# A change to a kernel

A Trainium2 kernel in Tile. Each change is traced through the code before it is run; then its result is given, and at the end why.

## The inputs

From the reference program:

~~~python
D_MODEL = 1024
BATCH = 1
SEQ = 256
DEPTH = 2
GRID_W = 64
HEAD_DIM = 64
ROPE_THETA = 10000.0
NEG_INF = -1e30
LN_EPS = 1e-5
A_HEADS = 8
A_KV_HEADS = 2
A_WINDOW = 128
A_BLOCK = 128
B_HEADS = 8
B_KH = 8
B_KW = 16
B_QW = 16
C_HEADS = 4
C_VDIM = 2 * HEAD_DIM
C_BLOCK = 128
D_WIDTH = 512
D_BLOCKS = 8
D_CONV = 4
LRU_C = 8.0
N_BRANCH = 4
BRANCH_W = 512
PEER_HEADS = 8
PEER_KEYS = 128
PEER_N = PEER_KEYS * PEER_KEYS
PEER_QDIM = 256
PEER_TOPK = 16
PEER_CHUNK = 128
ALPHA = (2.0 * DEPTH) ** 0.25
BETA = (8.0 * DEPTH) ** -0.25
A_Q = A_HEADS * HEAD_DIM
A_KV = A_KV_HEADS * HEAD_DIM
B_QKV = B_HEADS * HEAD_DIM
C_QK = C_HEADS * 2 * HEAD_DIM
C_V = C_HEADS * C_VDIM
GATE_COLS = N_BRANCH * D_MODEL
IN_SPLITS = (A_Q, A_KV, A_KV, B_QKV, B_QKV, B_QKV, C_QK, C_QK, C_V, D_WIDTH, D_WIDTH, GATE_COLS)
IN_COLS = A_Q + 2 * A_KV + 3 * B_QKV + 2 * C_QK + C_V + 2 * D_WIDTH + GATE_COLS
kernel_name = 'hybrid_gated_encoder'
~~~

The reference program's inputs, by name, type and shape:

~~~text
x: float32 [1, 256, 1024]
c: float32 [1, 1024]
w_ada: float32 [2, 1024, 6144]
b_ada: float32 [2, 6144]
w_in: float32 [2, 1024, 8960]
b_gate: float32 [2, 4096]
a_sink: float32 [2, 8]
b_rpb: float32 [2, 8, 15, 31]
c_lambda: float32 [2, 4, 64]
c_norm_g: float32 [2, 512]
d_conv_w: float32 [2, 4, 512]
d_conv_b: float32 [2, 512]
d_wa: float32 [2, 2, 8, 64, 64]
d_ba: float32 [2, 2, 512]
d_wx: float32 [2, 2, 8, 64, 64]
d_bx: float32 [2, 2, 512]
d_lam: float32 [2, 2, 512]
w_branch: float32 [2, 4, 512, 1024]
w_out: float32 [2, 1024, 1024]
ln_g: float32 [2, 2, 1024]
ln_b: float32 [2, 2, 1024]
p_wq: float32 [2, 1024, 2048]
p_subkeys: float32 [2, 8, 2, 128, 128]
p_u: float32 [2, 16384, 1024]
p_v: float32 [2, 16384, 1024]
~~~

## The kernel

This version passes the check below. Parts that the changes do not touch are left out, as marked.

~~~python
import math
from collections import deque
from contextlib import ExitStack
from itertools import cycle
import numpy as np
import concourse.bass as bass
import concourse.tile as tile
from concourse import mybir
F32 = mybir.dt.float32
F32R = mybir.dt.float32r
BF = mybir.dt.bfloat16
F16 = mybir.dt.float16
I32 = mybir.dt.int32
U32 = mybir.dt.uint32
AF = mybir.ActivationFunctionType
OP = mybir.AluOpType
AX = mybir.AxisListType.X
DEPTH, T, D = 2, 256, 1024
NC8 = 8
ALPHA = (2.0 * DEPTH) ** 0.25
EPS = 1e-5
NEG = -1e30
NAREA = 3
NCAND = 4 * 16 + 12 * 4
LATE = 320 + DEPTH * 384
VLAST = 3
GSCALE = 4096.0
P_BADA, P_BG, P_LNG, P_LNB = 0, 96, 160, 192
P_NG, P_CW, P_CB, P_BA, P_BX, P_LAM = 224, 232, 264, 272, 288, 304
NPRM = 320
C_ID, C_PERM, C_IOTA, C_COS, C_SIN, C_MA, C_MB = 0, 128, 256, 384, 640, 896, 1152
NCST = 1216
AQ, AK, AV, BQ, BK, BV, CQ, CK, CV, DX, DG, GATE = 0, 4, 5, 6, 10, 14, 18, 22, 26, 30, 34, 38
ADA = [n for m in range(8) for n in (8 + m, m)] + list(range(16, 48))
class Background:
    def __init__(self, width):
        self.active, self.pending = [None] * width, deque()
    def add(self, make):
        self.pending.append(make)
    def step(self, lane):
        if self.active[lane] is None:
            if not self.pending:
                return None
            self.active[lane] = self.pending.popleft()(lane)
        try:
            return next(self.active[lane])
        except StopIteration:
            self.active[lane] = None
            return 0.0
    def round(self):
        return any([self.step(i) is not None for i in range(len(self.active))])
    def run(self, budget):
        while budget > 0:
            c = self.step(0)
            if c is None:
                return 0.0
            budget -= c
        return -budget
class InOrder:
    def __init__(self, tc, engine):
        self.tc, self.engine = tc, engine
    def __getattr__(self, name):
        f = getattr(self.engine, name)
        return lambda *a, **k: self.tc.keep_in_program_order(f(*a, **k))
class Job:
    def __init__(self, src=None, mm=None, post=None, func=None, pre=None):
        self.src, self.mm, self.post, self.func, self.pre = src, mm, post, func, pre
        self.ready, self.hooks, self.area, self.split = False, [], False, None
def hybrid_encoder(tc, A, stop=None, dump=None):
    nc = tc.nc
    es = ExitStack()
    with es:
        pass
        pp = es.enter_context(tc.tile_pool(name="persist", bufs=1))
        big = es.enter_context(tc.tile_pool(name="big", bufs=1))
        hp = es.enter_context(tc.tile_pool(name="hp", bufs=1))
        st = es.enter_context(tc.tile_pool(name="stream", bufs=2))
        wk = es.enter_context(tc.tile_pool(name="work", bufs=2))
        dr = es.enter_context(tc.tile_pool(name="dram", bufs=1, space=bass.MemoryType.DRAM))
        ps = es.enter_context(tc.tile_pool(name="psum", bufs=1, space=bass.MemoryType.PSUM))
        _body(tc, nc, A, pp, big, hp, st, wk, ps, dr, stop, dump)
def _body(tc, nc, A, pp, big, hp, st, wk, ps, dr, stop, dump):
    V, S, PE = nc.vector, nc.scalar, nc.tensor
    VB, SB = InOrder(tc, V), InOrder(tc, S)
    def bank(k, shape, dt=F32, name="bk"):
        return ps.tile(shape, dt, name=f"{name}{k}", tag=f"k{k}")
    prm = pp.tile([128, NPRM], F32, name="prm")
    nc.sync.dma_start(prm, A["prm"])
    xd = dr.tile([128, NC8, T], F32, name="xd")
    mods = [pp.tile([128, 48], F32, name=f"mods{l}") for l in range(DEPTH)]
    sink = pp.tile([128, 16], F32, name="sink")
    lam = pp.tile([128, DEPTH], F32, name="lamv")
    cst = pp.tile([128, 896], F32, name="cst")
    ident, perm, iota = (cst[:, o:o + 128] for o in (C_ID, C_PERM, C_IOTA))
    cos, sin = cst[:, C_COS:C_COS + T], cst[:, C_SIN:C_SIN + T]
    mska = pp.tile([128, 2, 128], BF, name="mska")
    mskb = pp.tile([128, 64], BF, name="mskb")
    idbf = pp.tile([128, 128], BF, name="idbf")
    iota16 = pp.tile([128, 128], F16, name="iota16")
    ones = pp.tile([128, 1], F32, name="ones")
    sp2 = pp.tile([128, 16], F32, name="sp2")
    spn = pp.tile([128, 16], F32, name="spn")
    hba = pp.tile([128, 32], F32, name="hba")
    hbg = pp.tile([128, 64], F32, name="hbg")
    fold = pp.tile([128, 2, 2, NC8], F32, name="fold")
    opsc = pp.tile([128, NC8], F32, name="opsc")
    state = {"left": [], "leaving": []}
    def make_cact(parts=(0, 1)):
        if 0 in parts:
            one = wk.tile([1, 128], F32, name="onerow", tag="t1k", bufs=5)
            V.memset(one, 1.0)
            state["crow"] = one, []
            for k in range(2):
                c = wk.tile([1, 512], F32, name="crow", tag=f"e{k}", bufs=1)
                th = wk.tile([1, 512], F32, name="silu", tag="pts", bufs=2)
                S.dma_start(c, A["c"][:, k * 512:(k + 1) * 512])
                S.activation(th, c, AF.Tanh, scale=0.5)
                V.scalar_tensor_tensor(c, th, 1.0, c, op0=OP.add, op1=OP.mult)
                state["crow"][1].append(c)
        if 1 in parts:
            one, cs = state["crow"]
            cact = wk.tile([128, D], F32, name="cact", tag="cx", bufs=1)
            for k in range(2):
                p = bank(4 + k, [128, 512], name="cb")
                PE.matmul(p, one, cs[k], start=True, stop=True)
                S.activation(cact[:, k * 512:(k + 1) * 512], p, AF.Copy, scale=0.5)
            state["cact"] = cact
    make_cact()
    def late_setup():
        nc.sync.dma_start(cst, A["cst"][:, :896])
        late = state["raws"][:, NAREA * D:]
        tmp = late[:, :320]
        nc.sync.dma_start(tmp, A["cst"][:, 896:])
        for t, n in ((sink, "a_sink"),):
            nc.sync.dma_start(t, bass.AP(tensor=A[n].tensor, offset=A[n].offset, ap=[[0, 128], [1, 16]]))
        V.tensor_copy(mska, tmp[:, :256].rearrange("p (a b) -> p a b", a=2))
        V.tensor_copy(mskb, tmp[:, 256:])
        V.tensor_copy(idbf, ident)
        V.tensor_copy(iota16, iota)
        V.memset(ones, 1.0)
        V.tensor_scalar(hba, prm[:, P_BA:P_BA + 32], 0.5, None, op0=OP.mult)
        V.tensor_scalar(hbg, prm[:, P_BG:P_BG + 64], 0.5, None, op0=OP.mult)
        lt = late[:, 320:320 + DEPTH * 256].rearrange("p (l a b d) -> p l a b d", l=DEPTH, a=2, b=2)
        nc.sync.dma_start(lt.rearrange("p l a b d -> p (l a b d)"),
                          bass.AP(tensor=A["c_lambda"].tensor, offset=A["c_lambda"].offset, ap=[[0, 128], [1, DEPTH * 256]]))
        d2 = late[:, 320 + DEPTH * 256:].rearrange("p (a d) -> p a d", d=64)
        V.tensor_tensor(d2, lt.rearrange("p l a b d -> p (l a) b d")[:, :, 0], lt.rearrange("p l a b d -> p (l a) b d")[:, :, 1], op=OP.mult)
        s4 = wk.tile([128, DEPTH, 2], F32, name="lams", tag="tiny")
        V.tensor_reduce(s4.rearrange("p l a -> p (l a)"), d2, AX, OP.add)
        e4 = wk.tile([128, DEPTH, 2], F32, name="lame", tag="tiny")
        S.activation(e4, s4, AF.Exp)
        for l in range(DEPTH):
            V.tensor_tensor(lam[:, l:l + 1], e4[:, l, 0:1], e4[:, l, 1:2], op=OP.subtract)
            V.tensor_scalar(lam[:, l:l + 1], lam[:, l:l + 1], 0.8 - 0.6 * math.exp(-0.3 * l), None, op0=OP.add)
        lm = prm[:, P_LAM:P_LAM + 16]
        w = wk.tile([128, 6, 16], F32, name="sp", tag="tiny")
        V.tensor_scalar(w[:, 0], lm, -1.0, None, op0=OP.mult)
        V.tensor_tensor(w[:, 1], w[:, 0], lm, op=OP.min)
        S.activation(w[:, 1], w[:, 1], AF.Exp)
        V.tensor_scalar(w[:, 2], w[:, 1], 2.0, None, op0=OP.add)
        V.reciprocal(w[:, 3], w[:, 2])
        V.tensor_tensor(w[:, 2], w[:, 1], w[:, 3], op=OP.mult)
        V.tensor_tensor(w[:, 3], w[:, 2], w[:, 2], op=OP.mult)
        V.tensor_scalar(w[:, 4], w[:, 3], 2.0 / 19, 2.0 / 17, op0=OP.mult, op1=OP.add)
        for k in (15, 13, 11, 9, 7, 5, 3, 1):
            V.tensor_tensor(w[:, 4], w[:, 4], w[:, 3], op=OP.mult)
            V.tensor_scalar(w[:, 4], w[:, 4], 2.0 / k, None, op0=OP.add)
        V.tensor_tensor(w[:, 4], w[:, 4], w[:, 2], op=OP.mult)
        V.scalar_tensor_tensor(w[:, 5], w[:, 0], 0.0, w[:, 4], op0=OP.max, op1=OP.add)
        V.tensor_scalar(sp2, w[:, 5], 2.0, None, op0=OP.mult)
        V.tensor_scalar(spn, w[:, 5], -4.0, None, op0=OP.mult)
    bgs = dict(attn=Background(2), tail=Background(1), lru=Background(1), small=Background(1), topk=Background(1))
    def drain():
        drain_small()
        drain_small()
        while any([b.round() for b in bgs.values()]):
            pass
    def drained(b):
        while b.round():
            pass
    def drain_small():
        for make in state["left"]:
            bgs["small"].add(make)
        state["left"], state["leaving"] = state["leaving"], []
        drained(bgs["small"])
    def split_hi(hi, src, scale=1.0):
        return S.activation(hi, src, AF.Copy, scale=scale)
    def split_lo(lo, src, hi):
        return V.tensor_tensor(lo, src, hi.bitcast(F32), op=OP.subtract)
    def prod(out, whi, wlo, xhi, xlo, n, start=True, stop=True):
        for c in range(n):
            PE.matmul(out, wlo(c), xhi(c), start=start and c == 0, stop=False)
            PE.matmul(out, whi(c), xlo(c), start=False, stop=False)
            PE.matmul(out, whi(c), xhi(c), start=False, stop=stop and c == n - 1)
    def ada_load(l, i, buf, k=None):
        if k is None:
            nc.sync.dma_start(buf.rearrange("p a b -> p (a b)"), A["w_ada"][l, i])
        else:
            with behind(state["load"]):
                nc.sync.dma_start(buf[:, k], A["w_ada"][l, i, :, k * D:(k + 1) * D])
    def ada_sum(l, i, buf, ks=(0, 1)):
        for k in ks:
            n = ADA[2 * i + k]
            V.tensor_tensor_reduce(out=buf[:, k], in0=buf[:, k], in1=state["cact"], scale=1.0,
                                   scalar=prm[:, P_BADA + 48 * l + n:P_BADA + 48 * l + n + 1],
                                   op0=OP.mult, op1=OP.add, accum_out=mods[l][:, n:n + 1])
    def mains(ks):
        state["banks"] = cycle(ks)
    def main_bank(shape, name):
        return bank(next(state["banks"]), shape, name=name)
    def new_chunks(name):
        return big.tile([128, 8, T], F32, name=name, tag="gB2")
    def new_areas(tag, more=0):
        state["areas"] = big.tile([128, NAREA, 2, NC8, 128], F32R, name="areas", tag="gB0")
        state["raws"] = big.tile([128, NAREA * D + more], F32, name="raws", tag=tag)
    def area_load(i, j):
        nc.sync.dma_start(state["raws"][:, i * D:(i + 1) * D], j.src)
    def area_split(i, j):
        raw = state["raws"][:, i * D:(i + 1) * D].rearrange("p (c m) -> p c m", c=NC8)
        j.split = state["areas"][:, i, 0], state["areas"][:, i, 1]
        split_hi(j.split[0], raw)
        split_lo(j.split[1], raw, j.split[0])
    def behind(*ins):
        es = ExitStack()
        for i in ins:
            es.enter_context(tc.issue_after(i.ins))
        return es
    def new_h():
        hi = hp.tile([128, NC8, T], F32R, name="hhi", tag="hhi")
        lo = hp.tile([128, NC8, T], F32R, name="hlo", tag="hlo")
        return hi, lo
    def stats(r, m, direct):
        if m == 0:
            state["ss"] = wk.tile([128, 2, T], F32, name="lnss", tag="pts", bufs=2)
            state["rs"] = [r]
            S.activation(state["ss"][:, 1], r, AF.Square)
            return
        ss = state["ss"]
        sq = wk.tile([128, T], F32, name="sq", tag="t1k", bufs=5)
        S.activation(sq, r, AF.Square)
        if m < NC8 - direct:
            V.tensor_tensor(ss[:, 0], state["rs"][0], r, op=OP.add)
            state["rs"] = [ss[:, 0]]
        else:
            state["rs"].append(r)
        state["stats_end"] = V.tensor_tensor(ss[:, 1], ss[:, 1], sq, op=OP.add)
    def rsqrt(y, hv):
        w = wk.tile([128, 2, 2], F32, name="newton", tag="newton")
        V.tensor_scalar(w[:, 0].bitcast(I32), hv.bitcast(I32), -0.5, float(0x5f3759df - 2 ** 31 - 2 ** 22), op0=OP.mult, op1=OP.add)
        for k in range(3):
            for t in range(2):
                V.scalar_tensor_tensor(w[:, 1, t:t + 1], w[:, 0, t:t + 1], w[:, 0, t:t + 1], hv[:, t:t + 1], op0=OP.mult, op1=OP.mult)
            V.scalar_tensor_tensor(w[:, 0] if k < 2 else y, w[:, 1], 1.5, w[:, 0], op0=OP.subtract, op1=OP.mult)
    def bcast_col(out, col):
        PE.transpose(out, col.to_broadcast([128, 128]), ident)
    def norm(r, emit):
        with behind(state["stats_end"]):
            split_los(split_his(nsplit + 1 + sum(j.area for j in srcs[nsplit:nsplit + NAREA])))
        stp = bank(7, [128, 2, 2], name="lnst")
        for i, xs in enumerate((state["rs"], [state["ss"][:, 1]])):
            for k, x in enumerate(xs):
                for t in range(2):
                    PE.matmul(stp[:, i, t:t + 1], x[:, t * 128:(t + 1) * 128], ones, start=i == k == t == 0, stop=k == len(xs) - 1,
                              skip_group_check=True)
        w = wk.tile([128, 4, 2], F32, name="lnw", tag="lnw")
        V.tensor_scalar(w[:, 0], stp[:, 0], -1.0 / D, None, op0=OP.mult)
        V.tensor_scalar(w[:, 1], stp[:, 1], 1.0 / D, EPS, op0=OP.mult, op1=OP.add)
        for t in range(2):
            V.scalar_tensor_tensor(w[:, 2, t:t + 1], w[:, 0, t:t + 1], w[:, 0, t:t + 1], w[:, 1, t:t + 1], op0=OP.mult, op1=OP.subtract)
        V.tensor_scalar(w[:, 3], w[:, 2], -0.5, EPS / 2, op0=OP.mult, op1=OP.max)
        rs = wk.tile([128, 2, 2], F32, name="rs", tag="rs")
        rsqrt(rs[:, 0], w[:, 3])
        V.tensor_tensor(rs[:, 1], w[:, 0], rs[:, 0], op=OP.mult)
        b = [bank(6 + i, [128, T], name="lnb") for i in range(2)]
        for i in range(2):
            for t in range(2):
                bcast_col(b[i][:, t * 128:(t + 1) * 128], rs[:, i, t:t + 1])
        for ms in ((0,), (1, 2), (3, 4), (5, 6), (7,)):
            for i, op in enumerate((OP.mult, OP.add)):
                for m in ms:
                    V.tensor_tensor(r[:, m], r[:, m], b[i], op=op)
            for m in ms:
                emit(m)
    def norm_to_h(r, hi, lo, sc, sh, g, b):
        V.tensor_scalar(fold[:, 1, 0], g, ALPHA, None, op0=OP.mult)
        V.tensor_scalar(fold[:, 1, 1], b, ALPHA, None, op0=OP.mult)
        V.tensor_scalar(opsc, sc, 1.0, None, op0=OP.add)
# ... lines 288 to 291 left out
        def emit(m):
            h = wk.tile([128, T], F32, name="hf", tag="t1k", bufs=5)
            S.activation(h, r[:, m], AF.Identity, scale=fold[:, 0, 0, m:m + 1], bias=fold[:, 0, 1, m:m + 1])
            marks["hi"] = split_hi(hi[:, m], h)
            marks["lo"] = split_lo(lo[:, m], h, hi[:, m])
# ... lines 297 to 303 left out
    def areas_of(js, before, n):
        for i, j in enumerate(js[:NAREA]):
            j.area = True
            before[n].hooks.append(lambda i=i, j=j: area_load(i, j))
            before[n + 1 + i].hooks.append(lambda i=i, j=j: area_split(i, j))
    def start_chunk(m):
        ada_sum(0, m, state["ada"][:, m])
        if m == 0:
            state["h"] = new_h()
        hi, lo = state["h"]
        x = state["x"][:, m]
        V.tensor_scalar(opsc[:, m:m + 1], mods[0][:, 8 + m:9 + m], 1.0, None, op0=OP.add)
        h = wk.tile([128, T], F32, name="hf", tag="t1k", bufs=5)
        S.activation(h, x, AF.Identity, scale=opsc[:, m:m + 1], bias=mods[0][:, m:m + 1])
        split_hi(hi[:, m], h)
        split_lo(lo[:, m], h, hi[:, m])
    def start_x():
# ... lines 321 to 324 left out
        state["ada"] = big.tile([128, 8, 2, D], F32, name="ada0", tag="gA")
# ... lines 326 to 332 left out
    def start_end():
        x = state["x"]
        S.activation(x, x, AF.Copy, scale=ALPHA)
        S.dma_start(xd, x)
    def layer(l):
        pv = lambda o, w=1: prm[:, o:o + w]
        def mix_begin():
            m = big.tile([128, 64, T], F32, name="mixA", tag="gA")
            state["m"] = m
            state["bh"] = (big.tile([128, 24, T], F32R, name="mixB0", tag="gB0"), big.tile([128, 8, T], F32R, name="mixB2", tag="gB2"))
            mains((0, 1, 5))
            mf = m.rearrange("p a b -> p (a b)")
            state["wblk"] = mf[:, 55 * 256:63 * 256].rearrange("p (k j) -> p k j", k=16)
            nc.sync.dma_start(state["wblk"], A["d_w"][l])
            state["dxp"] = mf[:, 34 * 256:34 * 256 + 4 * 260].rearrange("p (c t) -> p c t", c=4)
            V.memset(state["dxp"][:, :, 0:2], 0.0)
            V.memset(state["dxp"][:, :, 258:259], 0.0)
        def w_in_job(n, post):
            def mm(hi, lo):
                out = main_bank([128, T], name="main")
                state["out"] = out
                xh, xl = state["h"]
                prod(out, lambda c: hi[:, c], lambda c: lo[:, c], lambda c: xh[:, c], lambda c: xl[:, c], NC8)
                return out
            return Job(src=A["w_in"][l, n], mm=mm, post=post)
        def rope_post(n, slot, scale):
            def post(out):
                raw = wk.tile([128, T], F32, name="ropex", tag="t1k", bufs=5)
                S.activation(raw, out, AF.Copy, scale=scale)
                def gen(lane):
                    yield 0.0
                    rot = bank(2, [128, T], name="rot")
                    PE.matmul(rot, perm, raw, start=True, stop=True)
                    dst = state["m"][:, slot]
                    V.tensor_tensor(dst, raw, cos, op=OP.mult)
                    t2 = wk.tile([128, T], F32, name="ropet", tag="t1k", bufs=5)
                    V.tensor_tensor(t2, rot, sin, op=OP.mult)
                    V.tensor_tensor(dst, dst, t2, op=OP.add)
                state["leaving"].append(gen)
            return post
        def copy_post(slot, scale=1.0):
            def post(out):
                S.activation(state["m"][:, slot], out, AF.Copy, scale=scale)
            return post
        def v_post(dst):
            def post(out):
                raw = wk.tile([128, T], F32, name="vx", tag="t1k", bufs=5)
                S.activation(raw, out, AF.Copy)
                def gen(lane):
                    yield 0.0
                    p = bank(2, [128, 2, 128], name="vt")
                    for t in range(2):
                        PE.transpose(p[:, t], raw[:, t * 128:(t + 1) * 128], ident)
                    V.tensor_copy(dst(), p)
                state["leaving"].append(gen)
            return post
        def vdst(slot, n, k):
            def f():
                v = state["m"][:, slot:slot + n].rearrange("p a b -> p (a b)").rearrange("p (t e) -> p t e", t=2)
                return v[:, :, k * 128:(k + 1) * 128]
            return f
        def vtok(slot, n):
            return state["m"][:, slot:slot + n].rearrange("p a b -> p (a b)").rearrange("p (t e) -> p t e", t=2)
        def bchunk(a, k):
            k = 16 * a + k
            return state["bh"][0][:, k] if k < 24 else state["bh"][1][:, k - 24]
        def bsplit(src, k):
            split_hi(bchunk(0, k), src)
            split_lo(bchunk(1, k), src, bchunk(0, k))
        def to_keys(e, lane):
            pt = bank(3 + lane, [128, 2, T], name="pt")
            for t in range(2):
                for kc in range(2):
                    PE.transpose(pt[:, kc, t * 128:(t + 1) * 128], e[:, t, kc * 128:(kc + 1) * 128], ident)
            S.activation(e, pt, AF.Copy)
            return e
        def e_tile(lane, g):
            if lane == 0:
                return wk.tile([128, 2, T], F32, name="e", tag=f"e{g}", bufs=1)
            return wk.tile([128, 2, T], F32, name="e", tag="pts", bufs=2)
        def scores(s, q, k, pb, mask):
            for t in range(2):
                PE.matmul(s[:, t], q[pb:pb + 64, t * 128:(t + 1) * 128], k[pb:pb + 64], start=True, stop=mask is None)
                if mask is not None:
                    mask(s, t)
        def mask_a(s, t):
            PE.matmul(s[:, t, 128 * (1 - t):128 * (2 - t)], idbf, mska[:, t], start=False, stop=True)
        def mask_b(s, t):
            PE.matmul(s[:, t].rearrange("p (a b) -> p a b", a=4), idbf, mskb[:, None, :].to_broadcast([128, 4, 64]), start=False, stop=True)
        def pair(lane, branch, c):
# ... lines 423 to 425 left out
            for g in range(2):
# ... lines 427 to 437 left out
                w = wk.tile([128, 5, 2], F32, name="aw", tag=f"aw{lane}", bufs=2)
                e = e_tile(lane, g)
                if branch == 0:
                    V.tensor_reduce(w[:, 0], s, AX, OP.max)
                    V.tensor_scalar(w[:, 1], w[:, 0], sink[:, 8 * l + h:8 * l + h + 1], -1.0, op0=OP.max, op1=OP.mult)
                    for t in range(2):
                        S.activation(e[:, t], s[:, t], AF.Exp, bias=w[:, 1, t:t + 1], accum_out=w[:, 2, t:t + 1])
                    S.activation(w[:, 3], w[:, 1], AF.Exp, bias=sink[:, 8 * l + h:8 * l + h + 1])
                else:
                    for t in range(2):
                        V.tensor_tensor_reduce(out=e[:, t], in0=s[:, t], in1=state["bias"][:, t, h], scale=1.0, scalar=-3e38,
                                               op0=OP.add, op1=OP.max, accum_out=w[:, 0, t:t + 1])
                    V.tensor_scalar(w[:, 1], w[:, 0], -1.0, None, op0=OP.mult)
                    for t in range(2):
                        S.activation(e[:, t], e[:, t], AF.Exp, bias=w[:, 1, t:t + 1], accum_out=w[:, 2, t:t + 1])
                yield 1.0
                if branch == 0:
                    V.tensor_tensor(w[:, 2], w[:, 2], w[:, 3], op=OP.add)
                V.reciprocal(w[:, 4], w[:, 2])
                for t in range(2):
                    V.tensor_scalar(e[:, t], e[:, t], w[:, 4, t:t + 1], None, op0=OP.mult)
                yield 0.6
                yield 0.0
                pts.append(to_keys(e, lane))
                yield 0.9
            for kc in range(2):
                for g in range(2):
                    PE.matmul(o[64 * g:64 * g + 64], vsl[g](kc), pts[g][:, kc], start=kc == 0, stop=kc == 1)
            bsplit(o, 4 * branch + c)
        def load_bias():
            b = state["m"][:, 39:55].rearrange("p a b -> p (a b)").rearrange("p (t h k) -> p t h k", h=8, t=2)
            state["bias"] = b
            for t in range(2):
                nc.sync.dma_start(b[:, t].rearrange("p h k -> p (h k)"), A["rpb"][l, t])
        def head_c(lane, c):
            m = state["m"]
            e = []
            w = wk.tile([128, 2, 5, 2], F32, name="cw", tag="cw", bufs=2)
            for g in range(2):
                s = bank(3 + g, [128, 2, T], name="s")
                scores(s, m[:, 13 + c], m[:, 17 + c], 64 * g, None)
                V.tensor_reduce(w[:, g, 0], s, AX, OP.max)
                V.tensor_scalar(w[:, g, 1], w[:, g, 0], -1.0, None, op0=OP.mult)
                e.append(e_tile(c % 2, g))
                for t in range(2):
                    S.activation(e[g][:, t], s[:, t], AF.Exp, bias=w[:, g, 1, t:t + 1], accum_out=w[:, g, 2, t:t + 1])
            yield 1.8
            V.reciprocal(w[:, :, 4], w[:, :, 2])
            V.tensor_scalar(w[:, 1, 4], w[:, 1, 4], lam[:, l:l + 1], -1.0, op0=OP.mult, op1=OP.mult)
            for t in range(2):
                V.tensor_scalar(e[1][:, t], e[1][:, t], w[:, 1, 4, t:t + 1], None, op0=OP.mult)
                V.scalar_tensor_tensor(e[0][:, t], e[0][:, t], w[:, 0, 4, t:t + 1], e[1][:, t], op0=OP.mult, op1=OP.add)
# ... lines 490 to 492 left out
            def tail(lane):
                yield 0.0
                o = bank(6 + c % 2, [128, T], name="oc")
                for kc in range(2):
                    PE.matmul(o, vtok(26, 4)[:, kc, 128 * c:128 * c + 128], pts[:, kc], start=kc == 0, stop=kc == 1)
                od = m[:, 13 + c]
                S.activation(od, o, AF.Copy)
                sq = wk.tile([128, T], F32, name="sqc", tag="t1k", bufs=5)
                S.activation(sq, o, AF.Square)
                yield 0.7
                stc = bank(2, [128, 2], name="stc")
                for t in range(2):
                    PE.matmul(stc[:, t:t + 1], sq[:, t * 128:(t + 1) * 128], ones, start=True, stop=True)
                ms = wk.tile([128, 2, 2], F32, name="msc", tag="cms", bufs=2)
                V.tensor_scalar(ms[:, 0], stc, 0.5 / 128, EPS / 2, op0=OP.mult, op1=OP.add)
# ... lines 508 to 513 left out
                ng = wk.tile([128, 1], F32, name="ngc", tag="cng", bufs=2)
# ... lines 515 to 560 left out
        jobs.append(Job(func=mix_begin))
        first = len(jobs)
        for c in range(4):
            def dxpost(out, c=c):
                S.activation(state["dxp"][:, c, 2:2 + T], out, AF.Copy)
# ... lines 566 to 568 left out
        jobs.append(Job(func=lambda: bgs["lru"].add(lru)))
# ... lines 570 to 573 left out
        def a_ready():
            for c in range(4):
                bgs["attn"].add(lambda lane, c=c: pair(lane, 0, c))
# ... lines 577 to 587 left out
                def b_ready():
                    drained(bgs["lru"])
                    load_bias()
                    for c in range(4):
                        bgs["attn"].add(lambda lane, c=c: pair(lane, 1, c))
# ... lines 593 to 597 left out
        begin_areas.append([j for j in jobs[first:] if j.src is not None])
        def gate_post(k):
            def post(out):
                S.activation(state["gt"][:, k], out, AF.Tanh, scale=0.5, bias=hbg[:, 32 * l + k:32 * l + k + 1])
            return post
        def gates_begin():
            state["gt"] = big.tile([128, 32, T], F32, name="mixG", tag="gB1")
        jobs.append(Job(func=gates_begin))
# ... lines 606 to 608 left out
                def c_ready():
                    drained(bgs["attn"])
                    def heads(lane):
                        for c in range(4):
                            yield from head_c(lane, c)
                            yield 0.0
                    bgs["attn"].add(heads)
                jobs.append(Job(func=c_ready))
        def merge_begin():
            drain()
            state["mx"] = new_h()
            state["r"] = state["m"][:, 5:13]
            nc.sync.dma_start(state["r"], xd)
        jobs.append(Job(func=merge_begin))
        def branch_job(m, half):
            def mm(hi, lo):
                out = main_bank([128, 2, T], name="main")
                for b in range(2):
                    o = 4 * (2 * half + b)
                    prod(out[:, b], lambda c: hi[:, 4 * b + c], lambda c: lo[:, 4 * b + c],
                         lambda c: bchunk(0, o + c), lambda c: bchunk(1, o + c), 4)
                return out
            def post(out):
                gt = state["gt"].rearrange("p (b m) t -> p b m t", m=NC8)[:, 2 * half:2 * half + 2, m]
                tag = "pts" if half else f"e{m % 2}"
                t = wk.tile([128, 2, T], F32, name="gm", tag=tag, bufs=2 if half else 1)
                V.scalar_tensor_tensor(t, gt, 1.0, out, op0=OP.add, op1=OP.mult)
                if half == 0:
                    state["acc"] = t
                else:
                    V.tensor_tensor(t, t, state["acc"], op=OP.add)
                    acc = wk.tile([128, T], F32, name="gacc", tag="t1k", bufs=5)
                    V.tensor_tensor(acc, t[:, 0], t[:, 1], op=OP.add)
                    xh, xl = state["mx"]
                    split_hi(xh[:, m], acc, scale=0.5)
                    V.scalar_tensor_tensor(xl[:, m], acc, 0.5, xh[:, m].bitcast(F32), op0=OP.mult, op1=OP.subtract)
# ... lines 645 to 648 left out
        def stage(i):
            buf = state["m"][:, 55:63].rearrange("p (a b) c -> p a (b c)", a=2)
            ada_load(l, 8 + i // 2, buf, i % 2)
        def staged(i):
            buf = state["m"][:, 55:63].rearrange("p (a b) c -> p a (b c)", a=2)
            ada_sum(l, 8 + i // 2, buf, (i % 2,))
# ... lines 655 to 658 left out
        def out_begin():
            new_areas("gB1")
            sk = new_chunks("subk").rearrange("p a (b c) -> p (a b) c", b=2)
            nc.sync.dma_start(sk, A["subk"][l])
            state["sk"] = sk
        def out_job(m):
            def mm(hi, lo):
                out = main_bank([128, T], name="main")
                xh, xl = state["mx"]
                prod(out, lambda c: hi[:, c], lambda c: lo[:, c], lambda c: xh[:, c], lambda c: xl[:, c], NC8)
                return out
            def post(out):
                r = state["r"][:, m]
                V.scalar_tensor_tensor(r, out, mods[l][:, 16 + m:17 + m], r, op0=OP.mult, op1=OP.add)
                stats(r, m, 1)
            return Job(src=A["w_out"][l, m], mm=mm, post=post)
# ... lines 675 to 680 left out
        def ln1():
            state["h"] = new_h()
            hi, lo = state["h"]
            norm_to_h(state["r"], hi, lo, mods[l][:, 32:40], mods[l][:, 24:32],
                      pv(P_LNG + 16 * l, 8), pv(P_LNB + 16 * l, 8))
        jobs.append(Job(func=ln1))
        def peer_begin():
            mains((0, 1, 5))
            state["GA"] = big.tile([128, 64, T], F32, name="GA", tag="gA")
            tk = big.tile([128, 8192], F32, name="topk", tag="gB1")
            o = 0
            def take(shape, dt=F32):
                nonlocal o
                n = int(np.prod(shape))
                a = tk[:, o:o + n]
                o += n
                if dt != F32:
                    a = a.bitcast(dt)
                if len(shape) == 2:
                    return a.rearrange("p (a b) -> p a b", a=shape[0])
                if len(shape) == 3:
                    return a.rearrange("p (a b c) -> p a b c", a=shape[0], b=shape[1])
                return a
# ... lines 704 to 715 left out
            ijg = wk.tile([128, 4, T, 2], F16, name="ijg", tag="cx", bufs=1)
# ... lines 717 to 721 left out
        jobs.append(Job(func=peer_begin))
        def top16(sets):
            for val, vals, idx, rep in sets:
                VB.max(vals[:, 0:8], val)
            for val, vals, idx, rep in sets:
                VB.match_replace(rep, vals[:, 0:8], val, -3e38)
            for val, vals, idx, rep in sets:
                VB.max(vals[:, 8:16], rep)
            for val, vals, idx, rep in sets:
                VB.max_index(idx[:, 0:8], vals[:, 0:8], val)
            for val, vals, idx, rep in sets:
                VB.max_index(idx[:, 8:16], vals[:, 8:16], rep)
        def scores_gen(k, q):
            def gen(lane):
                tk = state["tk"]
                yield 0.0
                sp = bank(2, [128, 2, 128], name="ssc")
                for t in range(2):
                    PE.matmul(sp[:, t], q[:, t * 128:(t + 1) * 128], state["sk"][:, k], start=True, stop=True)
                s = tk["s"][k]
                S.activation(s, sp, AF.Copy)
                def top(lane):
                    top16([(s[:, t], tk["sv"][t][:, k], tk["si"][:, 16 * t + k], tk["rep"][t]) for t in range(2)])
                    yield 2.05
                bgs["topk"].add(top)
            return gen
        def select_gen():
# ... lines 749 to 777 left out
            sm = wk.tile([128, 2, 16], F32, name="gsum", tag="tiny")
# ... lines 779 to 810 left out
        def slots(lo, hi):
            out = []
            for a, b, key in ((0, 64, "GA"), (64, 88, "GB0"), (88, 96, "GB2"), (96, 128, "GB1")):
                x, y = max(a, lo), min(b, hi)
                if x < y:
                    out.append(state[key][:, x - a:y - a])
            return out
        def weights_gen():
            NB = 4
# ... lines 820 to 822 left out
            def onehots(t0):
                a = wk.tile([128, 2, NB, 128], F16, name="oha", tag=f"e{t0 // NB % 2}", bufs=1)
                b = wk.tile([128, NB, 128], F16, name="ohb", tag="pts", bufs=2)
                V.tensor_tensor(view(a[:, 0]), cols, per_token("iT", t0), op=OP.is_equal)
                V.tensor_tensor(view(b), cols, per_token("jT", t0), op=OP.is_equal)
                V.tensor_tensor(view(a[:, 1]), view(a[:, 0]), per_token("gL", t0), op=OP.mult)
                V.tensor_tensor(view(a[:, 0]), view(a[:, 0]), per_token("gH", t0), op=OP.mult)
                return a, b
            state["GB0"] = big.tile([128, 24, T], F32, name="GB0", tag="gB0")
            state["GB2"] = big.tile([128, 8, T], F32, name="GB2", tag="gB2")
            state["GB1"] = big.tile([128, 32, T], F32, name="GB1", tag="gB1")
# ... lines 834 to 860 left out
        def topk_all(lane):
            yield from select_gen()
            yield from weights_gen()
        def wq_job(k):
            def mm(hi, lo):
                out = main_bank([128, T], name="main")
                xh, xl = state["h"]
                prod(out, lambda c: hi[:, c], lambda c: lo[:, c], lambda c: xh[:, c], lambda c: xl[:, c], NC8)
                return out
            def post(out):
                q = wk.tile([128, T], F32, name="qf", tag="t1k", bufs=5)
                S.activation(q, out, AF.Copy)
                state["leaving"].append(scores_gen(k, q))
                if k == 15:
                    drain_small()
                    drain_small()
                    bgs["topk"].add(topk_all)
# ... lines 878 to 881 left out
        def u_job(j):
            def mm(hi, lo):
                out = main_bank([128, T], name="main")
                xh, xl = state["h"]
                prod(out, lambda c: hi[:, c], lambda c: lo[:, c], lambda c: xh[:, c], lambda c: xl[:, c], NC8)
                return out
            def post(out):
                while j >= 64 and state["GB0"] is None:
                    bgs["topk"].step(0)
                dst = slots(j, j + 1)[0][:, 0]
                n = state["tok"]
                if n:
                    t = wk.tile([128, T], F32, name="gel", tag="t1k", bufs=5)
                    S.activation(t[:, :n], out[:, :n], AF.Gelu_apprx_tanh)
                    if n < T:
                        S.activation(dst[:, n:], out[:, n:], AF.Gelu_apprx_tanh)
                    V.tensor_tensor(dst[:, :n], dst[:, :n], t[:, :n], op=OP.mult)
                else:
                    S.activation(dst, out, AF.Gelu_apprx_tanh)
                state["jc"] = j + 1
# ... lines 902 to 904 left out
        def v_begin():
            drain()
            state["acc4"] = [bank(k, [128, 2, T], name="vacc") for k in range(4)]
        jobs.append(Job(func=v_begin))
        def v_job(j):
            def pre():
                src = slots(j, j + 1)[0][:, 0]
                tag = ("e0", "e1", "pts", "pts")[j % 4]
                w = wk.tile([128, 2, T], F32R, name="wv", tag=tag, bufs=2 if tag == "pts" else 1)
                split_hi(w[:, 0], src)
                split_lo(w[:, 1], src, w[:, 0])
                state["wv", j] = w[:, 0], w[:, 1]
            def three(m, hi, lo, wh, wl, first, last):
                o = state["acc4"][m // 2][:, m % 2]
                PE.matmul(o, hi[:, m], wl, start=first and m % 2 == 0, stop=False, skip_group_check=True)
                PE.matmul(o, lo[:, m], wh, start=False, stop=False, skip_group_check=True)
                PE.matmul(o, hi[:, m], wh, start=False, stop=last, skip_group_check=True)
            def mm(hi, lo):
                held.append((hi, lo) + state.pop(("wv", j)))
                if j < 128 - VLAST:
                    for m in range(NC8):
                        three(m, *held[-1], j == 0, False)
                    held.clear()
                elif j == 127:
                    for m in range(NC8):
                        for i, x in enumerate(held):
                            three(m, *x, False, i == VLAST - 1)
            return Job(src=A["p_v"][l, j], mm=mm, pre=pre)
        held = []
        def load_r():
            r = new_chunks("r2")
            new_areas("gA")
            nc.sync.dma_start(r, xd)
            state["r"] = r
        vjobs = []
        todo = [(l, 20 + i) for i in range(4)] + ([(l + 1, i) for i in range(8)] if l + 1 < DEPTH else [])
        def vstage(i, k):
            if k == 0:
                state["ada", i % 2] = hp.tile([128, 2, D], F32, name="adav", tag=("hhi", "hlo")[i % 2])
            ada_load(*todo[i], state["ada", i % 2], k)
        for j in range(128):
            vjobs.append(v_job(j))
            jobs.append(vjobs[-1])
            if j in (1, 3):
                vjobs[-1].hooks.append(lambda j=j: make_cact((j // 2,)))
            if j == 110:
                jobs.append(Job(func=load_r))
        for i in range(len(todo)):
            for k in range(2):
                vjobs[10 * i + 5 * k].hooks.append(lambda i=i, k=k: vstage(i, k))
                vjobs[10 * i + 5 * k + 4].hooks.append(lambda i=i, k=k: ada_sum(*todo[i], state["ada", i % 2], (k,)))
        if l + 1 < DEPTH:
            state["vjobs"] = vjobs
        def ln2():
            r = state["r"]
            gq = wk.tile([128, NC8], F32, name="gq", tag="gq", bufs=1)
            V.tensor_scalar(gq, mods[l][:, 40:48], 1.0 / GSCALE, None, op0=OP.mult)
            for m in range(NC8):
                V.scalar_tensor_tensor(r[:, m], state["acc4"][m // 2][:, m % 2], gq[:, m:m + 1], r[:, m],
                                       op0=OP.mult, op1=OP.add)
                stats(r[:, m], m, 2)
            g, b = pv(P_LNG + 16 * l + 8, 8), pv(P_LNB + 16 * l + 8, 8)
            if l + 1 < DEPTH:
                state["h"] = new_h()
                hi, lo = state["h"]
                norm_to_h(r, hi, lo, mods[l + 1][:, 8:16], mods[l + 1][:, 0:8], g, b)
            else:
                def emit(m):
                    S.activation(r[:, m], r[:, m], AF.Identity, scale=g[:, m:m + 1], bias=b[:, m:m + 1])
                    nc.sync.dma_start(A["out"][:, m], r[:, m])
                norm(r, emit)
        jobs.append(Job(func=ln2))
    jobs.append(Job(func=start_x))
    for m in range(NC8):
        jobs.append(Job(func=lambda m=m: start_chunk(m)))
    jobs.append(Job(func=start_end))
    jobs.append(Job(func=late_setup))
# ... lines 982 to 984 left out
        j.area = True
# ... lines 986 to 990 left out
    srcs = [j for j in jobs if j.src is not None]
    nload = nsplit = 0
    NRAW, LOOK = 3, 2
    def load(n):
        nonlocal nload
        while nload < min(n, len(srcs)):
            j = srcs[nload]
            if not j.area:
                j.raw = st.tile([128, NC8, 128], F32, name="raw", tag="raw", bufs=NRAW)
                state["load"] = nc.sync.dma_start(j.raw.rearrange("p a b -> p (a b)"), j.src)
            nload += 1
    def split_his(n):
        nonlocal nsplit
        lows = []
        while nsplit < min(n, len(srcs)):
            j = srcs[nsplit]
            if not j.area:
                load(nsplit + 1)
                hi = st.tile([128, NC8, 128], F32R, name="whi", tag="whi", bufs=LOOK + 1)
                lo = st.tile([128, NC8, 128], F32R, name="wlo", tag="wlo", bufs=LOOK + 1)
                split_hi(hi, j.raw)
                lows.append((lo, j.raw, hi))
                j.split = (hi, lo)
            nsplit += 1
        return lows
    def split_los(lows):
        for x in lows:
            split_lo(*x)
        ahead = 0
        n = nsplit
        while ahead < NRAW and n < len(srcs):
            ahead += not srcs[n].area
            n += 1
        load(n)
# ... lines 1025 to 1027 left out
    for i, j in enumerate(jobs):
# ... lines 1029 to 1041 left out
        if nxt.pre is not None:
            nxt.pre()
            nxt.ready = True
        with behind(*state.get("behind", ())):
            lows = split_his(k + 1 + LOOK)
            if lows:
                state["behind"] = ()
        hi, lo = j.split
        for f in j.hooks:
            f()
        for name in ("lru", "attn", "tail"):
            bgs[name].round()
        over = bgs["topk"].run(1.6 - over)
        split_los(lows)
        out = j.mm(hi, lo)
        if j.post is not None:
            last = lambda p=j.post, o=out: p(o)
        k += 1
    if last is not None:
        last()
    if dump is not None:
        dump(state)
def _consts():
    ident = np.eye(128, dtype=np.float32)
    perm = np.zeros((128, 128), np.float32)
    for m in range(128):
        perm[m + 32 if m % 64 < 32 else m - 32, m] = 1.0
    iota = np.broadcast_to(np.arange(128, dtype=np.float32), (128, 128))
    inv = (1.0 / (np.float32(10000.0) ** (np.arange(0, 64, 2, dtype=np.float32) / np.float32(64)))).astype(np.float32)
    ang = np.arange(T, dtype=np.float32)[:, None] * inv[None, :]
    p = np.arange(128)
    cos = np.cos(ang).astype(np.float32)[:, p % 32].T
    sin = np.sin(ang).astype(np.float32)[:, p % 32].T * np.where(p % 64 < 32, -1.0, 1.0).astype(np.float32)[:, None]
    q, k = np.arange(128)[:, None], np.arange(128)[None, :]
    ma = np.concatenate([np.where(k <= q, 0.0, NEG), np.where(k >= q, 0.0, NEG)], axis=1).astype(np.float32)
    qc, kc = q % 64, np.arange(64)[None, :]
    c0 = np.clip(qc - 8, 0, 48)
    mb = np.where((kc >= c0) & (kc < c0 + 16), 0.0, NEG).astype(np.float32)
    return np.ascontiguousarray(np.concatenate([ident, perm, iota, cos, sin, ma, mb], axis=1).astype(np.float32))
def _cols(a, n):
    return a.reshape(-1, n, 128).transpose(2, 0, 1).reshape(128, -1)
def _blocks(w):
    L, K, N = w.shape
    return np.ascontiguousarray(w.reshape(L, K // 128, 128, N // 128, 128).transpose(0, 3, 2, 1, 4)).reshape(L, N // 128, 128, K)
def layout(i):
    i = {k: np.asarray(v) for k, v in i.items()}
    heads = [c + 4 * g for c in range(4) for g in range(2)]
    o = {}
    o["x"] = np.ascontiguousarray(i["x"][0].T.reshape(8, 128, T).transpose(1, 0, 2))
    o["c"] = np.ascontiguousarray(i["c"])
    o["prm"] = np.ascontiguousarray(np.concatenate([
        _cols(i["b_ada"], 48), _cols(i["b_gate"], 32), _cols(i["ln_g"], 8), _cols(i["ln_b"], 8),
        _cols(i["c_norm_g"], 4), _cols(i["d_conv_w"], 4), _cols(i["d_conv_b"], 4),
        _cols(i["d_ba"], 4), _cols(i["d_bx"], 4), _cols(i["d_lam"], 4)], axis=1))
    o["cst"] = _consts()
    o["a_sink"] = np.ascontiguousarray(i["a_sink"])
    o["c_lambda"] = np.ascontiguousarray(i["c_lambda"])
    a = i["w_ada"].transpose(0, 2, 1).reshape(DEPTH, 48, 128, D)[:, ADA].reshape(DEPTH, 24, 2, 128, D)
    o["w_ada"] = np.ascontiguousarray(a.transpose(0, 1, 3, 2, 4)).reshape(DEPTH, 24, 128, 2 * D)
    w = i["w_in"]
    wa = w[:, :, :512].reshape(DEPTH, D, 8, 64)[:, :, heads].reshape(DEPTH, D, 512)
# ... lines 1103 to 1124 left out
def kernel(**inputs):
    import concourse.bacc as bacc
    from concourse.bass_utils import run_bass_kernel_spmd
    arrays = layout(inputs)
    nc = bacc.Bacc("TRN2", target_bir_lowering=False, num_devices=1)
    aps = {n: nc.dram_tensor(f"in_{n}", a.shape, mybir.dt.from_np(a.dtype), kind="ExternalInput").ap() for n, a in arrays.items()}
    aps["out"] = nc.dram_tensor("out_x", (128, NC8, T), F32, kind="ExternalOutput").ap()
    with tile.TileContext(nc) as tc:
        hybrid_encoder(tc, aps)
    r = run_bass_kernel_spmd(nc, [{f"in_{n}": a for n, a in arrays.items()}], core_ids=[0])
    y = r.results[0]["out_x"]
    return np.ascontiguousarray(y.transpose(1, 0, 2).reshape(D, T).T).reshape(1, T, D)
~~~

## The check

Each version is built for the chip and then run in the instruction-level simulator with its race detector on. The run must end, and the outputs must be finite and agree with the reference within bounds. A version can fail by a data race, a semaphore race, a deadlock, NaN or inf, wrong values, a read of memory that it has not written, or a refusal by the build. The simulator fills memory that was never written with NaN and refuses most reads of bytes that still belong to an earlier tile. Tile gives a tile its slot at its first write; tiles of one tag take their slots in the order in which the code first writes them, while other ready work may be reordered; a deadlock over slots is found when the kernel is built.

## Change 1, to the kernel above

~~~diff
--- before.py
+++ after.py
@@ -28,7 +28,7 @@
 P_BADA, P_BG, P_LNG, P_LNB = 0, 96, 160, 192
 P_NG, P_CW, P_CB, P_BA, P_BX, P_LAM = 224, 232, 264, 272, 288, 304
 NPRM = 320
-C_ID, C_PERM, C_IOTA, C_COS, C_SIN, C_MA, C_MB = 0, 128, 256, 384, 640, 896, 1152
+C_ID, C_IOTA, C_COS, C_SIN, C_MASK = 0, 128, 256, 512, 768
 NCST = 1216
 AQ, AK, AV, BQ, BK, BV, CQ, CK, CV, DX, DG, GATE = 0, 4, 5, 6, 10, 14, 18, 22, 26, 30, 34, 38
 ADA = [n for m in range(8) for n in (8 + m, m)] + list(range(16, 48))
@@ -90,8 +90,8 @@
     mods = [pp.tile([128, 48], F32, name=f"mods{l}") for l in range(DEPTH)]
     sink = pp.tile([128, 16], F32, name="sink")
     lam = pp.tile([128, DEPTH], F32, name="lamv")
-    cst = pp.tile([128, 896], F32, name="cst")
-    ident, perm, iota = (cst[:, o:o + 128] for o in (C_ID, C_PERM, C_IOTA))
+    cst = pp.tile([128, C_MASK], F32, name="cst")
+    ident, iota = (cst[:, o:o + 128] for o in (C_ID, C_IOTA))
     cos, sin = cst[:, C_COS:C_COS + T], cst[:, C_SIN:C_SIN + T]
     mska = pp.tile([128, 2, 128], BF, name="mska")
     mskb = pp.tile([128, 64], BF, name="mskb")
@@ -127,10 +127,10 @@
             state["cact"] = cact
     make_cact()
     def late_setup():
-        nc.sync.dma_start(cst, A["cst"][:, :896])
+        nc.sync.dma_start(cst, A["cst"][:, :C_MASK])
         late = state["raws"][:, NAREA * D:]
         tmp = late[:, :320]
-        nc.sync.dma_start(tmp, A["cst"][:, 896:])
+        nc.sync.dma_start(tmp, A["cst"][:, C_MASK:])
         for t, n in ((sink, "a_sink"),):
             nc.sync.dma_start(t, bass.AP(tensor=A[n].tensor, offset=A[n].offset, ap=[[0, 128], [1, 16]]))
         V.tensor_copy(mska, tmp[:, :256].rearrange("p (a b) -> p a b", a=2))
@@ -357,17 +357,16 @@
             return Job(src=A["w_in"][l, n], mm=mm, post=post)
         def rope_post(n, slot, scale):
             def post(out):
-                raw = wk.tile([128, T], F32, name="ropex", tag="t1k", bufs=5)
-                S.activation(raw, out, AF.Copy, scale=scale)
+                dst = state["m"][:, slot]
+                rot = wk.tile([128, T], F32, name="ropet", tag="t1k", bufs=5)
+                S.activation(dst, out, AF.Copy, scale=scale)
+                for a, b in ((0, 32), (32, 0), (64, 96), (96, 64)):
+                    nc.sync.dma_start(rot[a:a + 32], dst[b:b + 32])
                 def gen(lane):
                     yield 0.0
-                    rot = bank(2, [128, T], name="rot")
-                    PE.matmul(rot, perm, raw, start=True, stop=True)
-                    dst = state["m"][:, slot]
-                    V.tensor_tensor(dst, raw, cos, op=OP.mult)
-                    t2 = wk.tile([128, T], F32, name="ropet", tag="t1k", bufs=5)
-                    V.tensor_tensor(t2, rot, sin, op=OP.mult)
-                    V.tensor_tensor(dst, dst, t2, op=OP.add)
+                    V.tensor_tensor(dst, dst, cos, op=OP.mult)
+                    V.tensor_tensor(rot, rot, sin, op=OP.mult)
+                    V.tensor_tensor(dst, dst, rot, op=OP.add)
                 state["leaving"].append(gen)
             return post
         def copy_post(slot, scale=1.0):
@@ -945,8 +944,8 @@
         for j in range(128):
             vjobs.append(v_job(j))
             jobs.append(vjobs[-1])
-            if j in (1, 3):
-                vjobs[-1].hooks.append(lambda j=j: make_cact((j // 2,)))
+            if j in (2, 6):
+                vjobs[-1].hooks.append(lambda j=j: make_cact((0 if j == 2 else 1,)))
             if j == 110:
                 jobs.append(Job(func=load_r))
         for i in range(len(todo)):
@@ -1063,9 +1062,6 @@
         dump(state)
 def _consts():
     ident = np.eye(128, dtype=np.float32)
-    perm = np.zeros((128, 128), np.float32)
-    for m in range(128):
-        perm[m + 32 if m % 64 < 32 else m - 32, m] = 1.0
     iota = np.broadcast_to(np.arange(128, dtype=np.float32), (128, 128))
     inv = (1.0 / (np.float32(10000.0) ** (np.arange(0, 64, 2, dtype=np.float32) / np.float32(64)))).astype(np.float32)
     ang = np.arange(T, dtype=np.float32)[:, None] * inv[None, :]
@@ -1077,7 +1073,7 @@
     qc, kc = q % 64, np.arange(64)[None, :]
     c0 = np.clip(qc - 8, 0, 48)
     mb = np.where((kc >= c0) & (kc < c0 + 16), 0.0, NEG).astype(np.float32)
-    return np.ascontiguousarray(np.concatenate([ident, perm, iota, cos, sin, ma, mb], axis=1).astype(np.float32))
+    return np.ascontiguousarray(np.concatenate([ident, iota, cos, sin, ma, mb], axis=1).astype(np.float32))
 def _cols(a, n):
     return a.reshape(-1, n, 128).transpose(2, 0, 1).reshape(128, -1)
 def _blocks(w):
~~~

### Trace

1. The hunks, in order.
 - Constants: `C_PERM`, `C_MA` and `C_MB` go. The offsets become ID 0, IOTA 128, COS 256, SIN 512, MASK 768; `NCST` stays 1216.
 - `cst` shrinks from 896 to 768 columns, and `perm` goes.
 - `late_setup` loads columns 0..767 into `cst` and the rest into `tmp`.
 - `rope_post`: ScalarE writes `dst` in `mixA` directly. Four sync DMAs fill `rot` (tag `t1k`), and the generator has three VectorE operations in place. Bank 2 and one `t1k` tile per call are dropped.
 - V phase: the `make_cact` hooks move from j = 1, 3 to j = 2, 6 (tags `t1k`, `e0`, `e1`, `pts`, `cx`; banks 4, 5).
 - `_consts`: `perm` is removed from the array.

2. Constant layout. The host array is ident 0..127, iota 128..255, cos 256..511, sin 512..767, ma 768..1023, mb 1024..1087, so 1088 columns in all. `A["cst"][:, C_MASK:]` has 1088 - 768 = 320 columns, and `tmp = late[:, :320]` matches. `tmp[:, :256]` is ma and `tmp[:, 256:]` is mb. DRAM shapes come from `a.shape`, and no printed line reads `NCST`. The offsets agree.

3. Does the DMA permutation equal the matrix? The old `perm[m + 32 if m % 64 < 32 else m - 32, m]` gave rot[m] = raw[m+32] for m in 0..31 and 64..95, and raw[m-32] elsewhere. The pairs (0,32), (32,0), (64,96), (96,64) give rot[0:32] = dst[32:64], rot[32:64] = dst[0:32], rot[64:96] = dst[96:128] and rot[96:128] = dst[64:96]. They are equal, and all 128 partitions of `rot` are written.

4. Operands and ordering in rope. The source and destination of the DMAs are both SBUF fp32, with partitions in dim 0 and no cast, so the sync queue may carry them. The VectorE inputs `rot` and `sin` both start at partition 0, as do `dst` and `cos`. VectorE overwrites `dst` in the generator after four DMAs read it. These are tracked tile accesses, so the write carries waits for the completion of those reads and the queue's issue order is not relied upon. Each in-place operation has identical input and output patterns.

5. Does `dst`, now written at post time, clobber something live? It moves earlier by the delay of `leaving` and `left`. The calls that choose the slots are left out, and so is the body of `pair`; nothing printed shows an overlap. `t1k` pressure falls, since one tile is held where there used to be one and later a second.

6. The moved hooks and tags `e0`, `e1`. In job j of the V phase, `nxt.pre()` runs first (that is `pre(j+1)`), then the hooks of j, then `j.mm`. Hook at j = 2: `crow` takes `e0` and `e1`, whose holders wv0 and wv1 were read in jobs 0 and 1. `silu` needs a `pts` slot, with wv2 and wv3 holding both; wv2 is read by job 2's matmuls, which need no crow. Hence the chain advances.

7. Next, `pre(4)` in job 3 writes wv4 on `e0`, held by crow0 until part 1 reads it. Part 1 is now traced in job 6, after the matmuls of jobs 4 and 5 that need wv4 and wv5. Is this a cycle? `PE.matmul(p, one, cs[k])` writes banks 4 and 5, while `acc4` holds banks 0..3, and it reads only `one` and crow. No data edge leads from the matmuls of job 4 to it, so the scheduler may place it earlier. By itself this is not a cycle, though it needs part 1 hoisted over two jobs.

8. Who reads `state["cact"]`, and when? The hooks for `ada_sum` sit at `vjobs[10 * i + 5 * k + 4]`:
 - i=0,k=0: job 4.
 - i=0,k=1: job 9.
 - i=1,k=0: job 14.
 - Last in layer 0, with 12 entries in `todo`: i=11,k=1, job 119.

 `ada_sum` takes `in1=state["cact"]` at trace time. Formerly `make_cact((1,))` ran at job 3, before job 4. Now `make_cact((0 if j == 2 else 1,))` sets `state["cact"]` only at job 6, so job 4's sum takes whatever tile the name held before. Jobs 9 and later take the new one.

9. Which tile is that in layer 0? It is the one from the initial `make_cact()`, `cact` of tag `cx`, bufs=1. In `peer_begin` stands `ijg = wk.tile([128, 4, T, 2], F16, name="ijg", tag="cx", bufs=1)`, of the same tag with its single slot. So the first cact has to leave the slot before `ijg` is first written, yet the code now reads it again in V job 4, after the whole selection phase.

10. What does the build make of that late read? A tile's release depends on all its accessors. The release of the old cact therefore depends on job 4's `tensor_tensor_reduce`, and the first write of `ijg` needs that release. The sum also reads `buf = state["ada", 0]`, an `adav` tile with `tag=("hhi", "hlo")[i % 2]`, hence `hhi`, loaded in V job 0. That slot is held by the `hhi` half of `state["h"]`, which the matmuls of all wq and u jobs read. So the sum waits for the last u job.

11. Do the u jobs need `ijg`? `u_job.post` for j ≥ 96 writes a slot of `GB1`, tag `gB1`, whose holder is the `topk` tile until selection and the one-hot stage have used it. `u_job(127)` cannot get its main bank until earlier posts have read theirs; with banks 0, 1, 5 or a similar small set, those posts write `GB1`. `onehots` reads `per_token("iT", t0)`, `"jT"`, `"gL"`, `"gH"`. Their definitions and the writes of `ijg` are in left-out lines; the four-way shape [4, T, 2] in F16 fits these four values. The V weights in `pre` also come from G, written by that stage.

12. Closing the loop: the first write of `ijg` waits for the old cact's release; that waits for the job 4 sum; the sum for `adav` in `hhi`; that slot for the u matmuls; these, through their banks and posts, for the G slots and the selection; and the selection for `ijg`. Reordering cannot remove these edges, unlike the one in step 7. If the slot were instead handed over without counting the late read, the read would hit bytes owned by `ijg`, and later by nobody under that name, which would be a refused stale read.

13. Weighing. The constants and the rope rewrite hold up as printed. The fault is the part 1 hook at j = 6, behind the reader at job 4. It is met on every schedule in layer 0. Since releases count every accessor, the forecast is a slot deadlock found at the build; a refused read of another tile's bytes is second.

Verdict before the run: it deadlocks (chance of passing: 4 in 100).

### Result

The version deadlocked.

~~~text
DeadlockException: Deadlock detected!
Tile ngc_18185 (needed by I-18186, InstTensorScalarPtr from kernel.py::514) is waiting for a slot of tag 'cng' of pool 'work' (bufs=2); all of that tag's slots are held by ngc_17735, ngc_17977.
Tile raws_14683 (needed by I-15027, InstDMACopy from kernel.py::217) is waiting for a slot of tag 'gA' of pool 'big' (bufs=1); all of that tag's slots are held by GA_4409.
Tile ijg_4411 (needed by I-6244, InstActivation from kernel.py::64) is waiting for a slot of tag 'cx' of pool 'work' (bufs=1); all of that tag's slots are held by cact_106.
Tile ijg2_6573 (needed by I-6574, InstMatmult from kernel.py::802) is waiting for a slot of tag 'k2' of pool 'psum' (bufs=1); all of that tag's slots are held by ijg2_6240.
Tile gel_6624 (needed by I-6625, InstActivation from kernel.py::894) is waiting for a slot of tag 't1k' of pool 'work' (bufs=5); all of that tag's slots are held by gel_6366, gel_6416, gel_6471, gel_6526, gel_6566.
Tile main5_6744 (needed by I-6745, InstMatmult from kernel.py::192) is waiting for a slot of tag 'k5' of pool 'psum' (bufs=1); all of that tag's slots are held by main5_6599.
Tile main0_6799 (needed by I-6800, InstMatmult from kernel.py::192) is waiting for a slot of tag 'k0' of pool 'psum' (bufs=1); all of that tag's slots are held by main0_6639.
Tile whi_6773 (needed by I-6775, InstActivation from kernel.py::187) is waiting for a slot of tag 'whi' (without tag= or offset=, a tile's tag is its name) of pool 'stream' (bufs=3); all of that tag's slots are held by whi_6628, whi_6668, whi_6723.
Tile main1_6854 (needed by I-6855, InstMatmult from kernel.py::192) is waiting for a slot of tag 'k1' of pool 'psum' (bufs=1); all of that tag's slots are held by main1_6694.
Tile raw_6797 (needed by I-6798, InstDMACopy from kernel.py::999) is waiting for a slot of tag 'raw' (without tag= or offset=, a tile's tag is its name) of pool 'stream' (bufs=3); all of that tag's slots are held by raw_6637, raw_6692, raw_6742.
[cut]
~~~

## Trying a fix

Steps 8 to 12 found it: `ijg_4411` waits for `cx`, held by `cact_106`, which job 4's `ada_sum` still reads; the `gel`, `main` and `raws` waits queue behind, and the message is cut. Part 1 must precede that sum; job 4's hook does, moving least.

~~~diff
--- before.py
+++ after.py
@@ -945,5 +945,5 @@
             vjobs.append(v_job(j))
             jobs.append(vjobs[-1])
-            if j in (2, 6):
+            if j in (2, 4):
                 vjobs[-1].hooks.append(lambda j=j: make_cact((0 if j == 2 else 1,)))
             if j == 110:
~~~

The `make_cact` hook is appended before the `ada_sum` hooks, so job 4 reads the new `cact`, and `cact_106` is free before `ijg`. `pre(4)` and `pre(5)` are traced before part 1 and wait for `crow` on `e0` and `e1`, but part 1 needs neither job's matmuls, so no cycle forms. The main remaining risk is the earlier write of `dst` in `rope_post`, whose slot choices are left out. Chance of passing: 84 in 100.

The patched version passed the check.

The run confirms that part 1 at job 4 removes the deadlock, and the new `rope_post`, the shorter constants and part 0 at job 2 passed with it, though no run tested any of them alone; the patched version was not run on a chip. The patch cures the fault and gives up only the move of part 1 to job 6. Part 1 at job 6 with the sums moved later as well was not tried. No other printed place needs the same repair.

## Why change 1 failed

The deciding rule is that a slot frees only after every access of its tile, and that an access belongs to whichever tile the name holds when the line is traced. It comes from the code's tags and the message.

Before the change, part 1 was hooked at job 3, ahead of the first V-phase sum at job 4, so no printed line read the initial tile after `ijg`. The link through `hhi` is read from the code and is likely.

On a chip. The build stops while the instructions are being ordered, so no program exists and nothing reaches a chip.

The trace in hindsight. The forecast was right. Step 8 decided it, and steps 9, 10 and 12 close the cycle. The counts hold: 1088 - 768 = 320 columns, and the last hook is 10·11 + 5 + 4 = 119. Step 5 overstates one gap: most of the body of `pair` is printed, and only two short ranges of it are left out. The use of `ijg` in selection (step 11) rested on left-out lines; the message shows that the activation that first writes `ijg_4411` is stuck and that `ijg2_6573` waits in PSUM for `ijg2_6240`, but not which lines read `ijg`. It also shows `gel` tiles in all five `t1k` slots, so the u jobs' posts stall there too; step 11 names only the way through `GB1`. The doubt in step 5, whether writing `dst` earlier clobbers something, is answered for the check, since the patched version keeps the new `rope_post` and passed. Step 7's conclusion, that hoisting part 1 from job 6 would suffice there, is not run: the patched version traces part 1 before the matmuls of job 4.

To carry over. When a hook that rebinds a shared tile name is moved, list every trace-time reader of that name: a reader now ahead of the rebinding extends the old tile's life, and where a tile of the phase between needs that slot, as it must with a shared `bufs=1` tag, that can close a slot cycle.
